# A change to a kernel

A Trainium2 kernel in raw Bass. Each change is traced through the code before it is run; then its result is given, and at the end why.

## The inputs

From the reference program:

~~~python
D_MODEL = 2048
BATCH = 1
SEQ = 256
DEPTH = 2
HEAD_DIM = 128
N_MIX_HEADS = D_MODEL // HEAD_DIM
A_HEADS = 3 * N_MIX_HEADS // 4
A_WIDTH = A_HEADS * HEAD_DIM
B_GROUPS = N_MIX_HEADS - A_HEADS
B_GROUP_DIM = HEAD_DIM
B_WIDTH = B_GROUPS * B_GROUP_DIM
EVEN_IN_WIDTH = 3 * A_WIDTH + B_WIDTH
DILATED_CONFIGS = ((128, 1), (512, 4), (2048, 16))
C_HEADS = D_MODEL // (2 * HEAD_DIM)
C_QK_WIDTH = C_HEADS * 2 * HEAD_DIM
C_V_DIM = 2 * HEAD_DIM
ODD_IN_WIDTH = 2 * C_QK_WIDTH + C_HEADS * C_V_DIM
D_FF = 4 * D_MODEL
NUM_BUCKETS = 32
MAX_DISTANCE = 1024
BIAS_HEADS = A_HEADS + C_HEADS
Q_BLOCK = 128
NORM_EPS = 1e-6
NEG_INF = -1e30
N_EVEN = (DEPTH + 1) // 2
N_ODD = DEPTH // 2
kernel_name = "hybrid_dilated_fourier_diffattn_encoder"
_drawn_inputs = setup_inputs
def setup_inputs(seed: int = 0) -> dict:
    key = jax.random.key(seed)
    ks = jax.random.split(key, 20)
    f32 = jnp.float32
    nrm = lambda k, shape, s: jax.random.normal(k, shape, f32) * s
    return {
        'x': nrm(ks[0], (BATCH, SEQ, D_MODEL), 1.0),
        'norm_mix_g': 1.0 + nrm(ks[1], (DEPTH, D_MODEL), 0.02),
        'norm_ffn_g': 1.0 + nrm(ks[2], (DEPTH, D_MODEL), 0.02),
        'norm_final_g': 1.0 + nrm(ks[3], (D_MODEL,), 0.02),
        'rel_bias_table': nrm(ks[4], (NUM_BUCKETS, BIAS_HEADS), 0.3),
        'w_in_even': nrm(ks[5], (N_EVEN, D_MODEL, EVEN_IN_WIDTH), D_MODEL ** -0.5),
        'w_fnet': nrm(ks[6], (N_EVEN, B_GROUPS, B_GROUP_DIM, B_GROUP_DIM), B_GROUP_DIM ** -0.5),
        'w_out_even': nrm(ks[7], (N_EVEN, D_MODEL, D_MODEL), D_MODEL ** -0.5),
        'w_qkv_odd': nrm(ks[8], (N_ODD, D_MODEL, ODD_IN_WIDTH), D_MODEL ** -0.5),
        'lambda_q1': nrm(ks[9], (N_ODD, HEAD_DIM), 0.1),
        'lambda_k1': nrm(ks[10], (N_ODD, HEAD_DIM), 0.1),
        'lambda_q2': nrm(ks[11], (N_ODD, HEAD_DIM), 0.1),
        'lambda_k2': nrm(ks[12], (N_ODD, HEAD_DIM), 0.1),
        'subln_g': 1.0 + nrm(ks[13], (N_ODD, C_V_DIM), 0.02),
        'w_out_odd': nrm(ks[14], (N_ODD, D_MODEL, D_MODEL), D_MODEL ** -0.5),
        'w_ff1': nrm(ks[15], (DEPTH, D_MODEL, D_FF), D_MODEL ** -0.5),
        'w_ff2': nrm(ks[16], (DEPTH, D_FF, D_MODEL), 0.5 * D_FF ** -0.5),
    }
def setup_inputs(seed=0):
    import zlib
    import numpy as np
    out = dict(_drawn_inputs(seed))
    spreads = {}
    factors = {'norm_mix_g': 3.287,
     'norm_ffn_g': 3.589,
     'norm_final_g': 8.68,
     'lambda_q1': 3.092,
     'subln_g': 35.814,
     'lambda_q2': 3.531}
    for name, (base, spread) in spreads.items():
        noise = np.random.default_rng([zlib.crc32(name.encode()), seed]).standard_normal(out[name].shape)
        drawn = base * np.exp(spread * noise) if base else spread * noise
        out[name] = __import__('jax').numpy.asarray(drawn.astype(out[name].dtype))
    for name, factor in factors.items():
        out[name] = (out[name] * factor).astype(out[name].dtype)
    return out
~~~

## The kernel

This version passes the check below. Parts that the changes do not touch are left out, as marked.

~~~python
from contextlib import ExitStack
import math
import numpy as np
import concourse.bass as bass
from concourse import mybir
F32 = mybir.dt.float32
F32R = mybir.dt.float32r
ALU = mybir.AluOpType
ACT = mybir.ActivationFunctionType
AX_X = mybir.AxisListType.X
P = 128
D = 2048
SEQ = 256
KT = D // P
QT = SEQ // P
A_HEADS, GROUPS, C_HEADS = 12, 4, 8
HEADS = A_HEADS + C_HEADS
BUCKETS = 32
FF_CHUNKS = 4
EPS = 1e-6
SCALE = 1.0 / math.sqrt(P)
# ... lines 22 to 29 left out
COL_GROUPS = D // WIDE
# ... lines 31 to 34 left out
CHUNK_OF = {lo: c for c, (lo, hi) in enumerate(CHUNKS)}
WARM = 9
# ... lines 37 to 43 stand in the diff
    return U_QKV1 + 4 + 6 * min(h, LEAN1) + 4 * max(h - LEAN1, 0)
U_OUT0 = OPEN + 3 * A_HEADS
U_FF0 = U_OUT0 + KT
U_QKV1 = U_FF0 + 2 * KT * FF_CHUNKS
U_OUT1 = U_QKV1 + 6 * C_HEADS
U_FF1 = U_OUT1 + KT
UNITS = U_FF1 + 2 * KT * FF_CHUNKS
MIX_HEAD0 = A_HEADS - GROUPS
W_FF0 = 2 * A_HEADS + GROUPS
# ... lines 53 to 66 left out
G_OUT1 = G_FF0 + COL_GROUPS * FF_CHUNKS
G_FF1 = G_OUT1 + COL_GROUPS
G_LAST = G_FF1 + COL_GROUPS * (FF_CHUNKS - 1)
# ... lines 70 to 83 left out
def trunk(nc, first_x, x_fm, x_tok, opening, weights, final_gain, subln, lambdas, positions, w_fnet,
          channel_dft, position_dft, identity, out):
    ctx = ExitStack()
    with ctx:
# ... lines 88 to 123 left out
        ident = sb("ident", [P, P])
# ... lines 125 to 139 left out
        probs = logits
# ... lines 141 to 152 left out
        row_inv = sb("row_inv", [P, 2, QT])
        lam_inv = sb("lam_inv", [P, QT])
        part0, o_norm = pos_dft[:, 0, :, :], pos_dft[:, 1, :, :]
        attn = sb("attn", [P, QT, SEQ])
        attn_t = sb("attn_t", [P, 2, QT, SEQ], F32R)
# ... lines 158 to 163 stand in the diff
        o_sum, o_mean, o_inv = (o_stats[:, i, :] for i in range(3))
        acc = [pb(f"acc{i}", [P, 2 * SEQ]) for i in range(2)]
# ... lines 166 to 178 left out
        attn_store = nc.dram_tensor("attn_store", (P, 2 * SEQ), F32, kind="Internal").ap()
# ... lines 180 to 205 left out
        pt_ready, pt_copied, pt_split = sem("pt_ready"), sem("pt_copied"), sem("pt_split")
        attn_blocked, attn_stored, attn_turned = sem("attn_blocked"), sem("attn_stored"), sem("attn_turned")
# ... lines 208 to 225 left out
        def load_bias(eng, landed, line_head, first, last):
            for t in range(QT):
                src = bass.AP(bias_line.tensor, line_head * LINE + P * t, [[1, P], [LINE, last - first], [1, SEQ]])
                eng.dma_start(bias[:, first:last, t, :], src).then_inc(landed, 16)
        def store_rows(eng, t, lo, hi):
            eng.dma_start(out.rearrange("(t p) d -> p t d", p=P)[:, t, lo:hi], y[:, t, lo:hi]).then_inc(y_stored, 16)
# ... lines 232 to 242 stand in the diff
            return source.rearrange("p t (a j c) -> p t a j c", a=QT, j=QUADS)
        def turned_tile(flat, j):
            return flat.rearrange("p (i t a r) -> p a t i r", i=QUADS, t=QT, a=QT)[:, j, :, :, :]
        def turned_rows(flat, kt):
            return turned_tile(flat, kt)[:, ::-1, ::-1, ::-1]
        def token_blocks(tile):
            return tile.rearrange("p (t i r) -> p t i r", t=QT, i=QUADS)
        def out_of(h, j):
            return turned_tile(turned_out, j) if h < VECTOR1 else attn_flat[:, j * SEQ:(j + 1) * SEQ]
        def head_out(tile, h):
            return token_blocks(tile) if h < VECTOR1 else tile
# ... lines 254 to 289 left out
        def _(pool):
# ... lines 291 to 294 left out
            pool.dma_start(ident[:], identity).then_inc(small_landed, 16)
# ... lines 296 to 310 left out
            def exchange_attn(n):
                k = vector_turns(n)
# ... lines 313 to 319 stand in the diff
                spread_quadrants(attn_store, turned_attn, attn_turned)
            def exchange_output(h):
# ... lines 322 to 328 left out
                spread_quadrants(out_store, turned_out, out_turned)
            def output_inverse(h):
# ... lines 331 to 336 stand in the diff
                if h < VECTOR1:
                    exchange_attn(A_HEADS + h)
                output_inverse(h)
                if h < VECTOR1:
# ... lines 341 to 349 left out
        def _(act):
# ... lines 351 to 364 left out
            def narrow(u, w, o=0, ow=0, before=(), first=(), second=()):
                for step in before:
                    step()
                split_hi(2 * u + 4, o)
                for step in first:
                    step()
                copy_cross(u, w, o, ow)
                split_hi(2 * u + 5, o)
                for step in second:
                    step()
            def quarter(u, o=0, before=(), first=(), second=(), split=True):
                for step in before:
                    step()
                if split:
                    split_hi(2 * u + 4, o)
                for step in first:
                    step()
                if split:
                    split_hi(2 * u + 5, o)
                for step in second:
                    step()
# ... lines 386 to 404 left out
            def values_hi(layer, group, count):
# ... lines 406 to 417 left out
            def exps(m, s, heads_before):
                def step():
                    act.wait_ge(neg_ready, s + 1)
                    act.wait_ge(attn_ready, QT * heads_before)
                    for t in range(QT):
                        act.activation(probs[:, m, t, :], logits[:, m, t, :], ACT.Exp, bias=neg_max[:, m, t:t + 1],
                                       accum_out=row_sum[:, m, t:t + 1]).then_inc(exp_done, 1)
                return step
            def copy_attn(n):
                def step():
                    act.wait_ge(o_ready, n)
                    if by_vector(n):
                        act.wait_ge(attn_turned, 16 * QUADS * (vector_turns(n) + 1))
                        for kt in range(QT):
                            ins = act.activation(token_blocks(attn_t[:, 0, kt, :]), turned_rows(turned_attn, kt), ACT.Copy)
                        ins.then_inc(pt_copied, 1)
                    else:
                        act.wait_ge(pt_ready, tensor_turns(n) + 1)
                        act.activation(attn_t[:, 0, :, :], ps_attn_t[:, :, ::-1], ACT.Copy).then_inc(pt_copied, 1)
                return step
# ... lines 438 to 476 left out
            def copy_maps():
                act.wait_ge(map_ready, 1)
                act.activation(ch_map[:, :, 0, :], ps_o[:].rearrange("p (g e) -> p g e", g=GROUPS), ACT.Copy)
                act.activation(ch_map[:, :, 1, :], attn_flat.rearrange("p (g e) -> p g e", g=GROUPS), ACT.Copy
# ... lines 481 to 484 left out
            def hi_att0(h):
                def step():
                    act.wait_ge(o_ready, h + 1)
                    act.activation(mid[:, h, 0:SEQ], ps_o[:, 0:SEQ], ACT.Copy).then_inc(mid_hi, 1)
                return step
            def copy_mixed(g):
                def step():
                    act.wait_ge(mix1_ready, g + 1)
                    act.wait_ge(mix2_ready, g)
                    act.activation(mixed[:, 0, :], ps_scores[1][:, 0, :], ACT.Copy).then_inc(mix_copied, 1)
                return step
            def hi_mix(g):
                def step():
                    act.wait_ge(mix2_ready, g + 1)
                    act.activation(mid[:, A_HEADS + g, 0:SEQ], ps_aux[:, 0:SEQ], ACT.Copy).then_inc(mid_hi, 1)
                return step
            for h in range(A_HEADS):
                u, w, g = head0_unit(h), head0_narrow(h), h - MIX_HEAD0
                if h == 0:
                    narrow(u, w, before=[values_hi(0, 0, 0)])
# ... lines 505 to 513 stand in the diff
                    last = h % V_HEADS0 == V_HEADS0 - 1
                    group = h // V_HEADS0 + 1
                    quarter(u + 2, first=[exps(0, h, h)],
                            second=([copy_maps, exp_lambdas] if h == 0 else []) +
                            ([values_hi(0, group, group)] if last else []))
            def wide_stage(u0, g0, n, last=()):
                for g in range(COL_GROUPS):
                    for q in range(4):
                        u = u0 + 4 * g + q
                        if g == 0:
                            quarter(u, **last[q])
                        elif q == 0:
                            quarter(u, first=[squares(n, g0 + g - 1, g - 1)])
                        elif q == 1:
                            quarter(u, first=[turned_hi(n, g - 1)])
                        else:
# ... lines 530 to 536 stand in the diff
                def step():
                    act.wait_ge(inv_ready, (N_FFN0, N_FFN1)[J >= UP_GROUPS] + 1)
                    act.wait_ge(hidden_turned, QUADS * J + QUADS * oJ)
# ... lines 540 to 557 left out
            def up_group(J, u, g, m, n, o=0, oJ=0, om=0):
                start = [squares(n, groups_before(n) - 1, COL_GROUPS - 1)] if n is not None else []
                before = [turned_hi(n, COL_GROUPS - 1)] if n is not None else []
                if g:
                    before = [hi_hidden(J - 1, g - 1, oJ)]
# ... lines 563 to 573 left out
            def o_squares(h):
                def step():
                    act.wait_ge(o_ready, A_HEADS + h + 1)
                    if h:
                        act.wait_ge(osq_done, QT * h)
                    else:
                        act.wait_ge(sq_done, SQUARES * (N_MIX1 + 1))
                    for t in range(QT):
                        act.activation(o_sq[:, t, :], ps_o[:, t * SEQ:(t + 1) * SEQ], ACT.Square,
                                       accum_out=o_sum[:, t:t + 1]).then_inc(osq_done, 1)
                return step
            def hi_att1(h):
                def step():
                    if h < VECTOR1:
                        act.wait_ge(out_turned, 16 * QUADS * (h + 1))
                    else:
                        act.wait_ge(ot_ready, h - VECTOR1 + 1)
                    for j in range(2):
                        act.activation(head_out(mid[:, 2 * h + j, 0:SEQ], h), out_of(h, j), ACT.Copy,
                                       scale=sub_gain[:, j:j + 1]).then_inc(mid_hi, 1)
                return step
# ... lines 595 to 597 left out
            quarter(U_QKV1 + 3, second=[values_hi(1, 0, 3)])
            for h in range(C_HEADS):
                u, w, n, s = head1_unit(h), head1_narrow(h), A_HEADS + h, A_HEADS + 2 * h
                lean_before = h - 1 >= LEAN1
                last_values = [values_hi(1, VALUES_LAST, 3 + VALUES_LAST)] if h == LEAN1 else []
                if h == 0:
                    narrow(u, w)
# ... lines 605 to 627 stand in the diff
                        dict(before=[o_squares(end)], first=[hi_att1(end)]), none))
            feed_forward(act, 1, up_group, down_group)
            for g in range(COL_GROUPS):
                for q in range(4):
# ... lines 632 to 634 left out
                    elif g and q == 0:
                        first = [squares(N_FINAL, G_LAST + g - 1, g - 1)]
                    quarter(u, first=first, split=u + 2 < UNITS)
            last = COL_GROUPS - 1
            for t, rows in enumerate(Y_ACT):
                act.wait_ge(x_done, QT * (G_LAST + last) + t + 1)
                square_tokens(SQUARES * N_FINAL + QT * last + t, t, last)
                act.wait_ge(inv_ready, N_FINAL + t + 1)
                act.wait_ge(y_gained, QT * last)
# ... lines 644 to 648 left out
        def _(dve):
# ... lines 650 to 654 left out
            def narrow(u, w, evac, o=0, before=(), first=(), second=()):
                for step in before:
                    step()
                split_lo(2 * u + 4, o)
                for step in first:
                    step()
                evac()
                split_lo(2 * u + 5, o)
                for step in second:
                    step()
            def quarter(u, o=0, before=(), first=(), second=(), split=True):
                for step in before:
                    step()
                if split:
                    split_lo(2 * u + 4, o)
                for step in first:
                    step()
                if split:
                    split_lo(2 * u + 5, o)
                for step in second:
                    step()
# ... lines 676 to 694 left out
            def fourier_part(w, g):
                def step():
# ... lines 697 to 699 left out
                    dve.scalar_tensor_tensor(u_t, summed, 1.0, rstd[:], ALU.mult, ALU.mult).then_inc(scaled, 1)
# ... lines 701 to 707 left out
            def lo_gx(n, k, source, hi_to):
                dve.wait_ge(gx_hi, KT * n + hi_to + 1)
                dve.scalar_tensor_tensor(gx[:, k, SEQ:], source, gain[:, n, bass.ts(k, 1)],
                                         gx[:, k, 0:SEQ].bitcast(F32), ALU.mult, ALU.subtract).then_inc(gx_ready, 1)
# ... lines 712 to 717 left out
            def turn_x(n, group, g, i):
                def step():
# ... lines 720 to 722 left out
                    elif n == N_FFN0:
                        dve.wait_ge(mix1_ready, GROUPS)
# ... lines 725 to 758 left out
            def values_lo(layer, group, count):
                def step():
                    for t in range(QT):
                        v = v_of(group)
                        dve.wait_ge(v_hi_ready, QT * count + t + 1)
                        dve.scalar_tensor_tensor(v[:, 1, t, :], v_banks[layer][t], rstd_col[:, t:t + 1],
                                                 v[:, 0, t, :].bitcast(F32), ALU.mult, ALU.subtract
                                                 ).then_inc(v_split, 1)
                return step
            def score_rows(m, s, exps_before, head):
                def step():
# ... lines 770 to 775 stand in the diff
                    dve.tensor_reduce(row_max[:, m, :], logits[:, m, :, :], AX_X, ALU.max).then_inc(max_done, 1)
                    dve.wait_ge(max_done, s + 1)
                    dve.tensor_scalar(neg_max[:, m, :], row_max[:, m, :], -1.0, None, ALU.mult
                                      ).then_inc(neg_ready, 1)
                return step
            def lo_attn(n):
                def step():
                    dve.wait_ge(pt_copied, n + 1)
                    if by_vector(n):
                        for kt in range(QT):
                            ins = dve.tensor_tensor(token_blocks(attn_t[:, 1, kt, :]), turned_rows(turned_attn, kt),
                                                    token_blocks(attn_t[:, 0, kt, :].bitcast(F32)), ALU.subtract)
                        ins.then_inc(pt_split, 1)
                    else:
                        dve.tensor_tensor(attn_t[:, 1, :, :], ps_attn_t[:, :, ::-1], attn_t[:, 0, :, :].bitcast(F32),
                                          ALU.subtract).then_inc(pt_split, 1)
                return step
# ... lines 793 to 797 left out
            dve.tensor_scalar(gx[:, 0, 0:SEQ], summed, gain[:, N_MIX0, 0:1], None, ALU.mult).then_inc(gx_hi, 1)
# ... lines 799 to 803 left out
            dve.tensor_tensor(lam_prod[:], lam_in[:, 0:4:2], lam_in[:, 1:4:2], ALU.mult).then_inc(lam_steps, 1)
            dve.tensor_scalar(sub_gain[:], sub_gain_in[:], 1.0 - LAMBDA_INIT, None, ALU.mult).then_inc(lam_steps, 1)
# ... lines 806 to 825 left out
            def normalise(h):
                def step():
                    dve.wait_ge(exp_done, QT * (h + 1))
                    if h:
# ... lines 830 to 839 stand in the diff
                def step():
                    k = vector_turns(n)
# ... lines 842 to 848 stand in the diff
                def step():
                    dve.wait_ge(mid_hi, MADE0[tile] + 1)
# ... lines 851 to 853 left out
            def lo_att0(h):
                return lo_part(h, ps_o[:, 0:SEQ])
            def lo_mix(g):
                return lo_part(A_HEADS + g, ps_aux[:, 0:SEQ])
# ... lines 858 to 862 left out
            for h in range(A_HEADS):
# ... lines 864 to 866 left out
                to_q, to_k = heads_part(w, q, 2 * h, SCALE), heads_part(w + 1, k, 2 * h + 1)
                if h == 0:
                    narrow(u, w, to_q, before=[values_lo(0, 0, 0)], first=[token_rstd(N_MIX0)])
# ... lines 870 to 881 stand in the diff
                    last = h % V_HEADS0 == V_HEADS0 - 1
                    group = h // V_HEADS0 + 1
                    quarter(u + 2, first=softmax, second=[values_lo(0, group, group)] if last else [])
            def wide_stage(u0, g0, n, banks, last):
                for g in range(COL_GROUPS):
                    for q in range(4):
                        u, group = u0 + 4 * g + q, g0 + g
                        if g == 0 and q < 3:
                            quarter(u, **last[q])
                        elif q == 3:
                            quarter(u, first=[add_group(u, group, g, banks), turn_x(n, group, g, 0)],
                                    second=[turn_x(n, group, g, 1)])
                        elif q == 0:
                            quarter(u, first=[turn_x(n, group - 1, g - 1, 2)], second=[turn_x(n, group - 1, g - 1, 3)])
                        elif q == 1:
# ... lines 897 to 899 left out
            def norm_end(n):
                group, g = groups_before(n) - 1, COL_GROUPS - 1
                return (dict(first=[token_stats(n), turn_x(n, group, g, 2)], second=[turn_x(n, group, g, 3)]),
# ... lines 903 to 909 stand in the diff
                    dve.wait_ge(squared, QT * (J + 1) + QT * oJ)
                    if J % UP_GROUPS:
# ... lines 912 to 927 left out
            def hidden_end(J, g, m, oJ=0, om=0):
                return (dict(first=[turn_hidden(J, m, 2, oJ, om)], second=[turn_hidden(J, m, 3, oJ, om)]),
                        dict(first=[lo_hidden(g, m, om)]))
            def up_group(J, u, g, m, n, o=0, oJ=0, om=0):
# ... lines 932 to 934 left out
                elif n is not None:
# ... lines 936 to 950 left out
            def combine(h):
                def step():
# ... lines 953 to 955 left out
                    dve.reciprocal(row_inv[:], row_sum[:]).then_inc(soft_steps, 1)
# ... lines 957 to 963 left out
                    if h and by_vector(A_HEADS + h - 1):
                        dve.wait_ge(attn_blocked, vector_turns(A_HEADS + h))
                    else:
                        dve.wait_ge(pt_ready, tensor_turns(A_HEADS + h))
                    for t in range(QT):
                        dve.scalar_tensor_tensor(attn[:, t, :], probs[:, 1, t, :], lam_inv[:, t:t + 1],
                                                 part0[:, t, :], ALU.mult, ALU.add).then_inc(attn_ready, 1)
                return step
            def head_norm(h):
                def step():
# ... lines 974 to 979 left out
                    elif h:
                        dve.wait_ge(ot_ready, h - VECTOR1)
                    for t in range(QT):
                        dve.tensor_scalar(o_norm[:, t, :], ps_o[:, t * SEQ:(t + 1) * SEQ], o_inv[:, t:t + 1], None,
                                          ALU.mult).then_inc(onorm_ready, 1)
                return step
            def lo_att1(h):
                def step():
                    dve.wait_ge(mid_hi, MID_ATT1 + 2 * (h + 1))
                    for j in range(2):
                        lo, hi = head_out(mid[:, 2 * h + j, SEQ:], h), head_out(mid[:, 2 * h + j, 0:SEQ], h).bitcast(F32)
                        source = out_of(h, j)
                        for part in range(QT) if h < VECTOR1 else (slice(0, SEQ),):
                            ins = dve.scalar_tensor_tensor(lo[:, part], source[:, part], sub_gain[:, j:j + 1], hi[:, part],
                                                           ALU.mult, ALU.subtract)
                        ins.then_inc(mid_ready, 1)
                return step
            def turn_output(h):
                def step():
                    dve.wait_ge(onorm_ready, QT * (h + 1))
                    if h:
                        dve.wait_ge(out_stored, 16 * h)
                    dve.transpose(blocks_out(out_blocks), blocks_in(o_norm)).then_inc(out_blocked, 1)
                return step
            def scores1(m, h):
                return score_rows(m, A_HEADS + 2 * h + m, QT * A_HEADS + 4 * h, h)
# ... lines 1006 to 1009 left out
            quarter(U_QKV1 + 3, second=[values_lo(1, 0, 3)])
            dve.wait_ge(bias_second, 16 * QT)
            dve.wait_ge(lam_steps, 4)
            for h in range(C_HEADS):
                u, w, n = head1_unit(h), head1_narrow(h), 2 * A_HEADS + 4 * h
                lean_before = h - 1 >= LEAN1
                to_qa, to_ka = heads_part(w, q, n, SCALE), heads_part(w + 1, k, n + 1)
                to_qb, to_kb = heads_part(w + 2, q, n + 2, SCALE), heads_part(w + 3, k, n + 3)
                last_values = [values_lo(1, VALUES_LAST, 3 + VALUES_LAST)] if h == LEAN1 else []
                if h == 0:
                    narrow(u, w, to_qa, first=[token_rstd(N_MIX1)])
# ... lines 1021 to 1044 stand in the diff
                        dict(before=[head_norm(end)], first=[lo_att1(end)])))
            dve.wait_ge(qk_ready, 2 * A_HEADS + 4 * C_HEADS)
            feed_forward(dve, 1, up_group, down_group)
            end = hidden_end(2 * UP_GROUPS - 1, COL_GROUPS - 1, MID_FF1 + KT * FF_CHUNKS - TILES)
            def gained(t, g):
                dve.wait_ge(x_done, QT * (G_LAST + g) + t + 1)
                dve.tensor_tensor(y[:, t, columns(g)], x[:, t, columns(g)], gain_row[:, columns(g)], ALU.mult
# ... lines 1052 to 1058 left out
            for g in range(COL_GROUPS):
                for part in range(4):
# ... lines 1061 to 1063 left out
                    elif u < UNITS - 2:
                        quarter(u, first=[add_group(u, G_LAST + g, g, ffn_banks)] if part == 3 else [],
                                second=[gain_group(g - 1)] if g and part == 0 else [])
            last = COL_GROUPS - 1
            for t in range(QT):
                dve.wait_ge(*((first_rows_done, G_LAST + COL_GROUPS), (last_rows_done, 1))[t])
                dve.tensor_tensor(x[:, t, columns(last)], x[:, t, columns(last)], ffn_banks[last][t], ALU.add
                                  ).then_inc(x_done, 1)
                gained(t, last)
                dve.wait_ge(sq_done, SQUARES * N_FINAL + QT * last + t + 1)
# ... lines 1074 to 1076 left out
                dve.wait_ge(y_gained, QT * last + t + 1)
# ... lines 1078 to 1082 left out
        def _(pe):
            def narrow_half(n, w, kts, o=0, hooks=None):
                hooks = hooks or {}
# ... lines 1086 to 1099 left out
            def narrow(u, w, o=0, ow=0, hooks=({}, {})):
                if w > 1:
                    pe.wait_ge(acc_free, w - 1 + ow)
                narrow_half(2 * u, w, FIRST, o, hooks[0])
                narrow_half(2 * u + 1, w, SECOND, o, hooks[1])
# ... lines 1105 to 1122 left out
            def quarter(u, q, operand, banks, done, o=0, free=(), tiles=None, middle=(), late=(), after=(),
                        order=range(KT)):
                for part in range(2):
                    if tiles is not None:
                        ready, count = tiles
                        pe.wait_ge(ready, count + 4 * q + 2 * part + 2)
                    wide_half(2 * u + part, part, q, operand, banks, o, free if part == q == 0 else (),
                              late if part else (), done if part == 1 and q == 3 else None, order)
                    for step in after if part else middle:
                        step()
# ... lines 1133 to 1143 left out
            def spread(n):
                def step():
                    pe.wait_ge(inv_ready, n + 1)
                    for t in range(QT):
                        ins = pe.matmul(spread_bank[(N_MIX0, N_MIX1).index(n)][:, t * P:(t + 1) * P],
                                        rstd_col[:, t:t + 1].to_broadcast([P, P]), ident[:], start=True, stop=True)
# ... lines 1150 to 1155 left out
            def scores(m, qk, read):
                def step():
                    pe.wait_ge(qk_ready, qk)
                    if read:
                        pe.wait_ge(scores_read, read)
                    for t in range(QT):
                        ins = split_matmul(ps_scores[m][:, t, :], lambda a: q_t[:, a, t * P:(t + 1) * P],
                                           lambda b: k_t[:, b, :], True, True)
                    ins.then_inc(scores_ready, 1)
                return step
            def turn_attn(n):
                def step():
                    pe.wait_ge(attn_ready, QT * (n + 1))
                    if n == 0:
                        pe.wait_ge(map_copied, 1)
                    elif n <= A_HEADS:
                        pe.wait_ge(pt_split, n)
                    else:
                        pe.wait_ge(mid_ready, MID_ATT1 + 2 * (n - A_HEADS))
# ... lines 1175 to 1181 stand in the diff
                def step():
                    group, part = h // V_HEADS0, h % V_HEADS0
# ... lines 1184 to 1188 left out
                    for kt in range(QT):
                        ins = split_matmul(ps_o[:, 0:SEQ], lambda a: v[:, a, kt, part * P:(part + 1) * P],
                                           lambda b: attn_t[:, b, kt, :], kt == 0, kt == QT - 1)
                    ins.then_inc(o_ready, 1)
                return step
            def mix_channels(g):
# ... lines 1195 to 1205 left out
            def mix_positions(g):
# ... lines 1207 to 1238 left out
            for kt in range(KT):
                w, w_rest = hi_open[:, kt % OPEN_RING, :], lo_open[:, kt % OPEN_RING, :]
                hi, lo = ([gx[:, kt, a * SEQ + t * P:a * SEQ + (t + 1) * P] for t in range(QT)] for a in range(2))
                pe.wait_ge(gx_hi, kt + 1)
                pe.wait_ge(open_hi, kt + 1)
                for t in range(QT):
                    pe.matmul(v_banks[0][t], hi[t], w, start=kt == 0, stop=False)
                pe.wait_ge(gx_ready, kt + 1)
                for t in range(QT):
                    pe.matmul(v_banks[0][t], lo[t], w, start=False, stop=False)
                pe.wait_ge(open_lo, kt + 1)
                for t in range(QT):
                    ins = pe.matmul(v_banks[0][t], hi[t], w_rest, start=False, stop=kt == KT - 1)
                    if t == 0 and kt == KT - 1:
                        ins.then_inc(v_first_done, 1)
                ins.then_inc(open_used, 1)
                if kt == 1:
                    bias_rows()
            pe.wait_ge(small_landed, 16 * 3)
            for h in range(A_HEADS):
                u, w, g = head0_unit(h), head0_narrow(h), h - MIX_HEAD0
                if h == 0:
                    narrow(u, w, hooks=({}, {4: [token_sums]}))
# ... lines 1262 to 1278 stand in the diff
                    for q in range(4):
                        u, tiles = u0 + 4 * g + q, (mid_ready, m) if g == 0 else None
                        extra = hooks[q] if g == 0 else none
# ... lines 1282 to 1294 left out
            wide_stage(U_OUT0, G_OUT0, out_banks,
                       ((bank_read(v_split, QT * A_HEADS // V_HEADS0), narrow_free(W_FF0 - 1)),
                        (bank_read(scores_read, A_HEADS), bank_read(mix_copied, GROUPS)),
                        both(QT * (G_OUT0 + 1)), both(QT * (G_OUT0 + 2))),
                       MID_ATT0, (dict(late=[mix_channels(GROUPS - 1), turn_attn(A_HEADS - 1)], after=[mix_positions(GROUPS - 1)]),
                                  dict(middle=[attend0(A_HEADS - 1)]), none, none), ORDER0)
# ... lines 1301 to 1325 left out
            def attend1(h):
# ... lines 1327 to 1339 left out
            def turn_output(h):
                def step():
                    pe.wait_ge(onorm_ready, QT * (h + 1))
                    for j in range(2):
                        for t in range(QT):
                            ins = pe.transpose(attn_flat[:, j * SEQ + t * P:j * SEQ + (t + 1) * P],
                                               o_norm[:, t, j * P:(j + 1) * P], ident[:])
                    ins.then_inc(ot_ready, 1)
                return step
            def scores1(m, h):
                return scores(m, 2 * A_HEADS + 4 * h + 2 * m + 2, A_HEADS + 2 * h)
            def values1(group, u, q, **hooks):
                values_quarter(1, group, 3 + group if group else 0, u, q, **hooks)
# ... lines 1353 to 1358 left out
            values1(0, U_QKV1 + 2, 2, tiles=tiles, after=[spread(N_MIX1)])
            values1(0, U_QKV1 + 3, 3, tiles=tiles)
            for h in range(C_HEADS):
                u, w = head1_unit(h), head1_narrow(h)
                lean_before = h - 1 >= LEAN1
                if h == 0:
                    narrow(u, w)
# ... lines 1366 to 1372 stand in the diff
                if lean_before:
# ... lines 1374 to 1380 stand in the diff
                    values1(group_v, u + 4, part, middle=[scores1(1, h)])
                    values1(group_v, u + 5, part + 1)
            end = C_HEADS - 1
            wide_stage(U_OUT1, G_OUT1, out_banks,
# ... lines 1385 to 1387 left out
                       MID_ATT1, (dict(middle=[scores1(1, end)]),
                                  dict(late=[turn_attn(HEADS - 1)], after=[attend1(end)]),
                                  dict(after=[turn_output(end)]), none))
            feed_forward(pe, 1, up_group, down_group)
            wide_stage(UNITS - KT, G_LAST, ffn_banks, last_free(G_LAST), MID_FF1 + KT * (FF_CHUNKS - 1))
# ... lines 1393 to 1405 left out
def feed_forward(eng, layer, up_group, down_group):
    u0, g0 = (U_FF0, U_FF1)[layer], (G_FF0, G_FF1)[layer]
    m0, j0 = (MID_FF0, MID_FF1)[layer], layer * UP_GROUPS
    def up(chunk, c=0):
        u, m, J = u0 + 2 * KT * chunk, m0 + KT * chunk, j0 + COL_GROUPS * chunk
        n = (N_FFN0, N_FFN1)[layer]
        for g in range(COL_GROUPS):
            up_group(J + g, u + 4 * g, g, m + TILES * g, n if chunk == g == 0 else None,
                     2 * KT * c, COL_GROUPS * c, KT * c)
    def down(chunk, c=0):
        u, m = u0 + 2 * KT * chunk + KT, m0 + KT * (chunk + 1) - TILES
        G, J = g0 + COL_GROUPS * chunk, j0 + COL_GROUPS * (chunk + 1) - 1
        for g in range(COL_GROUPS):
# ... lines 1419 to 1427 stand in the diff
        return list(w.reshape(KT, P, w.shape[1] // P, P).transpose(2, 1, 0, 3).reshape(-1, P, KT * P))
    def group(w, col, order=range(KT)):
# ... lines 1430 to 1433 left out
    def mlp(w1, w2):
        parts = []
        for c in range(FF_CHUNKS):
# ... lines 1437 to 1448 left out
    for h in range(C_HEADS):
        units += [t[2 * h], t[n + 2 * h], t[2 * h + 1], t[n + 2 * h + 1]]
        if h < LEAN1:
# ... lines 1452 to 1476 left out
    return onehot, a_head_row, channel, position, np.eye(P, dtype=np.float32)
# ... lines 1478 to 1507 left out
~~~

## The check

Each version is built for the chip and then run in the instruction-level simulator with its race detector on. The run must end, and the outputs must be finite and agree with the reference within bounds. A version can fail by a data race, a semaphore race, a deadlock, NaN or inf, wrong values, a read of memory that it has not written, or a refusal by the build. The simulator fills memory that was never written with NaN and refuses most reads of bytes that still belong to an earlier tile.

## Change 1, to the kernel above

~~~diff
--- before.py
+++ after.py
@@ -37,7 +37,7 @@
 V_HEADS0, V_HEADS1 = 4, 2
 LEAN1 = C_HEADS - V_HEADS1
 VALUES_LAST = C_HEADS // V_HEADS1 - 1
-VECTOR1 = LEAN1
+VECTOR0, VECTOR1 = A_HEADS - 2, LEAN1
 def head0_unit(h):
     return OPEN + 3 * h
 def head1_unit(h):
@@ -158,6 +158,7 @@
         hidden_tok = bias[:, C_HEADS:C_HEADS + 2, :, :].rearrange("p a t k -> p a (t k)")
         hidden_blocks = hidden_tok.rearrange("p t (k j c) -> p t k j c", j=QUADS, c=QUAD)
         turned_attn = sb("turned_attn", [P, 2 * SEQ])
+        attn_blocks0 = attn[:].rearrange("p t k -> p (t k)")
         attn_blocks1, out_blocks, turned_out = (bias[:, C_HEADS + i, :, :].rearrange("p t k -> p (t k)") for i in range(3))
         o_sq = mixed
         o_stats = sb("o_stats", [P, 3, QT])
@@ -232,11 +233,13 @@
         def columns(g):
             return slice(g * WIDE, (g + 1) * WIDE)
         def by_vector(n):
-            return A_HEADS <= n < A_HEADS + VECTOR1
+            return 0 < n <= VECTOR0 or A_HEADS <= n < A_HEADS + VECTOR1
         def vector_turns(n):
-            return min(max(n - A_HEADS, 0), VECTOR1)
+            return min(max(n - 1, 0), VECTOR0) + min(max(n - A_HEADS, 0), VECTOR1)
         def tensor_turns(n):
             return n - vector_turns(n)
+        def attn_of(n):
+            return probs[:, 0, :, :] if n < A_HEADS else attn[:]
         def blocks_out(flat):
             return flat.rearrange("p (j t a r) -> p t a j r", j=QUADS, t=QT, a=QT)
         def blocks_in(source):
@@ -313,7 +316,7 @@
                 pool.wait_ge(attn_blocked, k + 1)
                 if k:
                     pool.wait_ge(attn_turned, 16 * QUADS * k)
-                pool.dma_start(attn_store, attn_blocks1).then_inc(attn_stored, 16)
+                pool.dma_start(attn_store, attn_blocks0 if n < A_HEADS else attn_blocks1).then_inc(attn_stored, 16)
                 pool.wait_ge(attn_stored, 16 * (k + 1))
                 if n:
                     pool.wait_ge(pt_split, n)
@@ -331,6 +334,8 @@
                 pool.wait_ge(omean_ready, h + 1)
                 pool.tensor_tensor(o_inv, o_mean, minus_half[:], ALU.pow).then_inc(oinv_ready, 1)
             token_inverse(N_MIX0)
+            for n in range(1, VECTOR0 + 1):
+                exchange_attn(n)
             token_inverse(N_FFN0)
             token_inverse(N_MIX1)
             for h in range(C_HEADS):
@@ -505,9 +510,8 @@
                     narrow(u + 1, w + 1)
                 else:
                     mixing = g > 0
-                    narrow(u, w, first=[copy_mixed(g - 1)] if mixing else [],
-                           second=[copy_attn(h - 1)] + ([hi_mix(g - 1)] if mixing else []))
-                    narrow(u + 1, w + 1, second=[hi_att0(h - 1)])
+                    narrow(u, w, second=([hi_att0(h - 2)] if h > 1 else []) + ([copy_mixed(g - 1)] if mixing else []))
+                    narrow(u + 1, w + 1, second=([hi_mix(g - 1)] if mixing else []) + [copy_attn(h - 1)])
                 if g >= 0:
                     narrow(u + 2, w + 2, first=[exps(0, h, h)])
                 else:
@@ -530,7 +534,8 @@
                             quarter(u)
             none = dict()
             wide_stage(U_OUT0, G_OUT0, N_FFN0,
-                       (dict(first=[copy_mixed(GROUPS - 1), copy_attn(A_HEADS - 1)], second=[hi_mix(GROUPS - 1)]),
+                       (dict(first=[hi_att0(A_HEADS - 2), copy_mixed(GROUPS - 1), copy_attn(A_HEADS - 1)],
+                             second=[hi_mix(GROUPS - 1)]),
                         dict(first=[hi_att0(A_HEADS - 1)]), none, none))
             load_bias(act, bias_second, A_HEADS, 0, C_HEADS)
             def rectify(J, u, oJ, o):
@@ -605,23 +610,26 @@
                     narrow(u + 1, w + 1)
                     narrow(u + 2, w + 2, first=[exps(0, s, n)])
                 elif not lean_before:
-                    narrow(u, w, second=[copy_attn(n - 1)])
-                    narrow(u + 1, w + 1)
-                    narrow(u + 2, w + 2, before=[o_squares(h - 1)], first=[exps(0, s, n)], second=last_values)
+                    narrow(u, w)
+                    narrow(u + 1, w + 1, first=[copy_attn(n - 1)])
+                    narrow(u + 2, w + 2, first=[exps(0, s, n)])
                 else:
-                    narrow(u, w, first=[exps(1, s - 1, n - 1)], second=[hi_att1(VECTOR1 - 1)])
+                    narrow(u, w, first=[exps(1, s - 1, n - 1)])
                     narrow(u + 1, w + 1, second=[copy_attn(n - 1)])
                     narrow(u + 2, w + 2, first=[exps(0, s, n)])
                 if lean_before:
-                    narrow(u + 3, w + 3, before=[o_squares(h - 1)], second=[hi_att1(h - 1)])
+                    narrow(u + 3, w + 3, before=[o_squares(h - 1)], second=[hi_att1(h - 2), hi_att1(h - 1)])
+                elif h:
+                    narrow(u + 3, w + 3, before=[o_squares(h - 1)], second=last_values)
                 else:
                     narrow(u + 3, w + 3)
                 if h < LEAN1:
                     last = h % V_HEADS1 == V_HEADS1 - 1
                     group_v = h // V_HEADS1 + 1
-                    quarter(u + 4, first=[exps(1, s + 1, n)], second=[hi_att1(h - 1)] if h else [])
+                    quarter(u + 4, first=[exps(1, s + 1, n)])
                     now = last and h < LEAN1 - 1
-                    quarter(u + 5, second=[values_hi(1, group_v, 3 + group_v)] if now else [])
+                    quarter(u + 5, second=([hi_att1(h - 1)] if h else []) +
+                            ([values_hi(1, group_v, 3 + group_v)] if now else []))
             end = C_HEADS - 1
             wide_stage(U_OUT1, G_OUT1, N_FFN1,
                        (dict(first=[exps(1, A_HEADS + 2 * end + 1, HEADS - 1)]), dict(first=[copy_attn(HEADS - 1)]),
@@ -770,6 +778,11 @@
                     dve.wait_ge(scores_ready, s + 1)
                     if exps_before:
                         dve.wait_ge(exp_done, exps_before)
+                    if 0 < s < A_HEADS:
+                        if by_vector(s - 1):
+                            dve.wait_ge(attn_blocked, vector_turns(s))
+                        else:
+                            dve.wait_ge(pt_ready, tensor_turns(s))
                     dve.tensor_tensor(logits[:, m, :, :], ps_scores[m][:], bias[:, head, :, :], ALU.add
                                       ).then_inc(scores_read, 1)
                     dve.wait_ge(scores_read, s + 1)
@@ -830,10 +843,8 @@
                         dve.wait_ge(attn_ready, QT * h)
                     dve.reciprocal(row_inv[:, 0, :], row_sum[:, 0, :]).then_inc(soft_steps, 1)
                     dve.wait_ge(soft_steps, h + 1)
-                    if h:
-                        dve.wait_ge(pt_ready, h)
                     for t in range(QT):
-                        dve.tensor_scalar(attn[:, t, :], probs[:, 0, t, :], row_inv[:, 0, t:t + 1], None, ALU.mult
+                        dve.tensor_scalar(probs[:, 0, t, :], probs[:, 0, t, :], row_inv[:, 0, t:t + 1], None, ALU.mult
                                           ).then_inc(attn_ready, 1)
                 return step
             def turn_attn(n):
@@ -842,7 +853,7 @@
                     dve.wait_ge(attn_ready, QT * (n + 1))
                     if k:
                         dve.wait_ge(attn_stored, 16 * k)
-                    dve.transpose(blocks_out(attn_blocks1), blocks_in(attn[:])
+                    dve.transpose(blocks_out(attn_blocks0 if n < A_HEADS else attn_blocks1), blocks_in(attn_of(n))
                                   ).then_inc(attn_blocked, 1)
                 return step
             def lo_part(tile, source):
@@ -870,12 +881,12 @@
                     narrow(u + 1, w + 1, to_k)
                     dve.wait_ge(bias_first, 16 * QT)
                 else:
-                    narrow(u, w, to_q, second=[lo_attn(h - 1)] + ([lo_mix(g - 1)] if g > 0 else []) +
+                    narrow(u, w, to_q, second=([lo_att0(h - 2)] if h > 1 else []) +
                            ([negative_lambda] if h == 1 else []))
-                    narrow(u + 1, w + 1, to_k, second=[lo_att0(h - 1)])
+                    narrow(u + 1, w + 1, to_k, second=([lo_mix(g - 1)] if g > 0 else []) + [lo_attn(h - 1)])
                 if h == BIAS_FIRST:
                     dve.wait_ge(bias_rest, 16 * QT)
-                softmax = [score_rows(0, h, QT * h, h), normalise(h)]
+                softmax = [score_rows(0, h, QT * h, h), normalise(h)] + ([turn_attn(h)] if by_vector(h) else [])
                 if g >= 0:
                     narrow(u + 2, w + 2, fourier_part(w + 2, g), first=softmax)
                 else:
@@ -903,7 +914,7 @@
                         dict(first=[turned_lo(n, g)]))
             none = dict()
             wide_stage(U_OUT0, G_OUT0, N_FFN0, out_banks,
-                       (dict(first=[lo_attn(A_HEADS - 1)], second=[lo_mix(GROUPS - 1)]),
+                       (dict(first=[lo_att0(A_HEADS - 2), lo_attn(A_HEADS - 1)], second=[lo_mix(GROUPS - 1)]),
                         dict(first=[lo_att0(A_HEADS - 1)]), none))
             def turn_hidden(J, m, i, oJ=0, om=0):
                 def step():
@@ -1021,24 +1032,25 @@
                     narrow(u + 1, w + 1, to_ka)
                     narrow(u + 2, w + 2, to_qb, first=[scores1(0, h)])
                 elif not lean_before:
-                    narrow(u, w, to_qa, second=[lo_attn(A_HEADS + h - 1)])
-                    narrow(u + 1, w + 1, to_ka)
-                    narrow(u + 2, w + 2, to_qb, before=[head_norm(h - 1)], first=[scores1(0, h)],
-                           second=[turn_output(h - 1)] + last_values)
+                    narrow(u, w, to_qa)
+                    narrow(u + 1, w + 1, to_ka, first=[lo_attn(A_HEADS + h - 1)])
+                    narrow(u + 2, w + 2, to_qb, first=[scores1(0, h)])
                 else:
-                    narrow(u, w, to_qa, first=[scores1(1, h - 1), combine(h - 1)], second=[lo_att1(VECTOR1 - 1)])
+                    narrow(u, w, to_qa, first=[scores1(1, h - 1), combine(h - 1)])
                     narrow(u + 1, w + 1, to_ka, second=[lo_attn(A_HEADS + h - 1)])
                     narrow(u + 2, w + 2, to_qb, first=[scores1(0, h)])
                 if lean_before:
-                    narrow(u + 3, w + 3, to_kb, before=[head_norm(h - 1)], second=[lo_att1(h - 1)])
+                    narrow(u + 3, w + 3, to_kb, before=[head_norm(h - 1)], second=[lo_att1(h - 2), lo_att1(h - 1)])
+                elif h:
+                    narrow(u + 3, w + 3, to_kb, before=[head_norm(h - 1)], second=[turn_output(h - 1)] + last_values)
                 else:
                     narrow(u + 3, w + 3, to_kb)
                 if h < LEAN1:
                     last = h % V_HEADS1 == V_HEADS1 - 1
                     group_v = h // V_HEADS1 + 1
-                    quarter(u + 4, first=[scores1(1, h), combine(h), turn_attn(A_HEADS + h)],
-                            second=[lo_att1(h - 1)] if h else [])
-                    quarter(u + 5, second=[values_lo(1, group_v, 3 + group_v)] if last and h < LEAN1 - 1 else [])
+                    quarter(u + 4, first=[scores1(1, h), combine(h), turn_attn(A_HEADS + h)])
+                    quarter(u + 5, second=([lo_att1(h - 1)] if h else []) +
+                            ([values_lo(1, group_v, 3 + group_v)] if last and h < LEAN1 - 1 else []))
             end = C_HEADS - 1
             wide_stage(U_OUT1, G_OUT1, N_FFN1, out_banks,
                        (dict(first=[scores1(1, end), combine(end)]), dict(before=[lo_attn(HEADS - 1)]),
@@ -1175,7 +1187,7 @@
                     for kt in range(QT):
                         for t in range(QT):
                             ins = pe.transpose(ps_attn_t[:, kt, t * P:(t + 1) * P],
-                                               attn[:, t, kt * P:(kt + 1) * P], ident[:])
+                                               attn_of(n)[:, t, kt * P:(kt + 1) * P], ident[:])
                     ins.then_inc(pt_ready, 1)
                 return step
             def attend0(h):
@@ -1262,17 +1274,21 @@
                     narrow(u + 1, w + 1, hooks=({4: [spread(N_MIX0)]}, {4: [group_maps]}))
                     pe.wait_ge(line_copied, 1)
                 elif g > 0:
-                    narrow(u, w, hooks=({}, {4: [mix_channels(g - 1), turn_attn(h - 1)], 8: [mix_positions(g - 1)]}))
-                    narrow(u + 1, w + 1, hooks=({}, {4: [attend0(h - 1)]}))
+                    narrow(u, w, hooks=({}, {8: [mix_channels(g - 1)]}))
+                    narrow(u + 1, w + 1, hooks=({8: [mix_positions(g - 1)]}, {}))
+                elif h == 1:
+                    narrow(u, w, hooks=({}, {4: [turn_attn(0)]}))
+                    narrow(u + 1, w + 1)
                 else:
-                    narrow(u, w, hooks=({}, {4: [turn_attn(h - 1)]}))
-                    narrow(u + 1, w + 1, hooks=({}, {4: [attend0(h - 1)]}))
+                    narrow(u, w)
+                    narrow(u + 1, w + 1)
+                attend = [attend0(h - 1)] if h else []
                 if g >= 0:
-                    narrow(u + 2, w + 2, hooks=({8: [scores(0, 2 * h + 2, h)]}, {}))
+                    narrow(u + 2, w + 2, hooks=({8: [scores(0, 2 * h + 2, h)]}, {8: attend}))
                 else:
                     group = h // V_HEADS0 + 1
                     values_quarter(0, group, group, u + 2, h % V_HEADS0,
-                                   middle=[scores(0, 2 * h + 2, h)] + ([lambda_sums] if h == 0 else []))
+                                   middle=[scores(0, 2 * h + 2, h)] + ([lambda_sums] if h == 0 else []), after=attend)
             none = dict()
             def wide_stage(u0, g0, banks, free, m, hooks=(none,) * 4, order=range(KT)):
                 for g in range(COL_GROUPS):
@@ -1366,7 +1382,7 @@
                     narrow(u + 1, w + 1)
                 elif not lean_before:
                     narrow(u, w)
-                    narrow(u + 1, w + 1, hooks=({}, {8: [attend1(h - 1)]}))
+                    narrow(u + 1, w + 1)
                 else:
                     narrow(u, w, hooks=({8: [scores1(1, h - 1)]}, {}))
                     narrow(u + 1, w + 1, hooks=({}, {4: [turn_attn(A_HEADS + h - 1)]}))
@@ -1374,7 +1390,7 @@
                     narrow(u + 2, w + 2, hooks=({8: [scores1(0, h)]}, {8: [attend1(h - 1)]}))
                     narrow(u + 3, w + 3, hooks=({}, {8: [turn_output(h - 1)]}))
                 else:
-                    narrow(u + 2, w + 2, hooks=({8: [scores1(0, h)]}, {}))
+                    narrow(u + 2, w + 2, hooks=({8: [scores1(0, h)]}, {8: [attend1(h - 1)] if h else []}))
                     narrow(u + 3, w + 3)
                 if h < LEAN1:
                     group_v, part = h // V_HEADS1 + 1, 2 * (h % V_HEADS1)
@@ -1419,9 +1435,9 @@
             down_group(u + 4 * g, G + g, g, J, m, 2 * KT * c, COL_GROUPS * c, KT * c)
     up(0)
     down(0)
-    with eng.Fori(0, FF_CHUNKS - 2) as c:
-        up(1, c)
-        down(1, c)
+    for chunk in range(1, FF_CHUNKS - 1):
+        up(chunk)
+        down(chunk)
     up(FF_CHUNKS - 1)
 def weight_units(w_in, w_out0, ff1, ff2, w_qkv, w_out1):
     def tiles(w):
~~~

### Trace

1. The diff in order.
- Constants: VECTOR0 = 10, VECTOR1 = 6.
- `attn_blocks0` is a flat view of `attn`.
- `by_vector` and `vector_turns` are widened, and `attn_of(n)` picks `probs[:, 0]` in layer 0.
- Pool stores `attn_blocks0` for n < 12 and runs `exchange_attn(1..10)`.
- ACT layer 0: `hi_att0` moves a head later; `copy_mixed`, `hi_mix` and `copy_attn` move. ACT layer 1: `copy_attn`, `o_squares`, `hi_att1` and `last_values` move.
- DVE: `score_rows` gains a wait, `normalise` works in place and loses its `pt_ready` wait, `turn_attn` serves layer 0, and the steps move as on ACT.
- PE: `turn_attn` reads `attn_of(n)`, and the attend, mix and turn hooks move.
- `feed_forward`: `Fori` becomes a Python loop.

2. Counts. `by_vector` is true for n = 1..10 and 12..17. `vector_turns`: n=1 gives 0, n=2 gives 1, n=10 gives 9, n=11 and n=12 give 10, n=13 gives 11, n=18 gives 16. `tensor_turns`: n=0 gives 0, n=1 gives 1, n=11 gives 1, n=12 gives 2, n=18 gives 2, n=19 gives 3. PE turns must therefore be 0, 11, 18, 19. The hooks call 0 (h==1), 11 (out stage), 18 (lean h=7) and 19 (layer 1's out stage), so `pt_ready` reaches 1, 2, 3, 4. DVE turns are 1..10 from `softmax` and 12..17 from `quarter(u + 4)`. Pool exchanges match both lists.

3. Can `score_rows` overwrite weights still being turned, since `probs = logits`? For s=1 it waits `pt_ready` >= 1, which is turn 0 on PE. For s=2 it waits `attn_blocked` >= 1, and for s=11 it waits >= 10. The wait skips s=12, although turn 11 reads `probs[:, 0]` on PE. DVE has already run `lo_attn(11)`, which waits `pt_copied` 12; ACT gives that after `pt_ready` >= 2. Ordered.

4. In-place `normalise`: reads and writes are the same addresses, so the Trainium skill's partial-overlap hazard for two-port modes does not arise. It waits `exp_done` 2(h+1). `turn_attn(h)` then waits `attn_ready` 2(h+1), which gives the same-engine wait that the skill's VectorE page demands for read after write.

5. `attn` as block buffer. Turn 1 has k=0 and no store pending; layer 0 no longer writes `attn` in the printed `normalise`. Turn 2 waits `attn_stored` 16, and turn 10 waits 144. Pool's store of n waits `attn_blocked` k+1, and for DRAM reuse it waits `attn_turned` 64k. Does `combine(0)` write `attn` before store 10 has read it? DVE's `lo_attn(10)` waits `pt_copied` 11, which follows ACT's wait on `attn_turned` 640, which follows Pool's wait on `attn_stored` 160. Ordered. In layer 1, `combine(1)` waits `attn_blocked` 11, and `combine(7)` waits `pt_ready` 3, the value left by turn 18.

6. `turned_attn` reuse: exchange n waits `pt_split` n, so head n-1's ACT and DVE reads are over; n=12 waits 12, with k=10. `attn_t`: `copy_attn(n)` waits `o_ready` n, so the previous attend has read it. Only one exchange at a time adds to `attn_turned`, so no count mixes two rounds. The consumer for n=1 wants 64, for n=10 wants 640, and for n=12 wants 704.

7. Shapes: `probs[:, 0, :, :]` is [128, 2, 256], just as `attn[:]` is; `blocks_in` splits 256 into a, j, c, and `blocks_out` takes 512 flat columns. Both DVE operands lie in SBUF. Reversal in `turned_rows` matches `ps_attn_t[:, :, ::-1]`, the form used for tensor turns in both layers.

8. Does the order in which `mid` tiles are made still agree with `MADE0`? Old: att0..att7, mix0, att8, mix1, att9, mix2, att10, mix3, att11. New: head 8 makes att6; head 9 makes att7, mix0; head 10 att8, mix1; head 11 att9, mix2; the stage att10, mix3, att11. The sequence is identical on both ACT and DVE, so `mid_hi` and `mid_ready` keep their meaning.

9. Cycles in layer 0. For head 9, PE runs `mix_channels(0)` in unit u, ACT `copy_mixed(0)` at the end of u, PE `mix_positions(0)` early in u+1, and ACT/DVE the mix parts and then attn 8 at the end of u+1. `attend0(8)` comes in u+2's second half, after `scores`. `hi_att0(7)` at head 9 needs `o_ready` 8, issued at head 8. In the out stage, ACT's `hi_att0(10)` needs `o_ready` 11, given by `attend0(10)` at the end of head 11, before the mix and turn of the late hooks. Each wait points backwards. The exact `ps_o` wait in `attend0` is left out; its natural producer, `lo_att0(h-2)`, runs in unit u, before the attend in u+2.

10. Values. `attend0(2)` now falls beside the production of group 1 at head 3. The old code also read group 0 for head 3 after that production, so groups cannot share one buffer; at head 7 group 2 is made while group 1 is read, and head 3's attend is long past. The body of `v_of` is left out.

11. Layer 1. For h=1, copy and lo parts come in u+1, scores in u+2's first half, `attend1(0)` in its second, the norm and output turn in u+3, and `hi_att1(0)` at u+5. Pool does the output exchange before exchanging the next attention, whose turn is at u+4, so it is not held. Head 6 has no u+5, so att1(5) is made at head 7's u+3, then att1(6); order is kept. PE's `turn_attn(19)` waits `MID_ATT1` + 14, which that supplies. Group 3's values at head 6's u+3 precede `attend1(6)` at head 7.

12. Is the unrolled loop equivalent? `up(1, c)` adds 32c units, 4c groups and 16c tiles; for chunk 2 the direct constants add the same. Weight units and semaphore targets are unchanged. Other engines' weight issue is left out, but its counts see the same increments.

13. Nothing printed fails. The riskiest new access is head 12's score write into `probs[:, 0]` after PE turn 11, closed by `lo_attn(11)` waiting `pt_copied` 12. Residual risk lies in the omitted waits of `attend0`, the mix steps and `values_hi`. The forecast is a pass.

Verdict before the run: it passes the check (chance of passing: 84 in 100).

### Result

The version deadlocked.

~~~text
DeadlockException: Deadlock detected!
simulate(): machine quiescent with 32 timeline(s) still parked — deadlock:
  core 0 I-14897: parked on SemWait { wait: SyncWait { sync_type: semaphore, id: 142, ant_name: Some("mid_ready"), wait_mode: sem_ge_imm, wait_value: Some(92), wait_reg: None }, receive_overhead_ns: 29 }
  core 0 I-18911: parked on SemWait { wait: SyncWait { sync_type: semaphore, id: 132, ant_name: Some("lo_ready"), wait_mode: sem_ge_reg, wait_value: None, wait_reg: Some("SP_tmp_104") }, receive_overhead_ns: 0 }
  core 0 I-2386: parked on SemWait { wait: SyncWait { sync_type: semaphore, id: 133, ant_name: Some("w_used"), wait_mode: sem_ge_imm, wait_value: Some(452), wait_reg: None }, receive_overhead_ns: 4 }
  core 0 I-379: parked on SemWait { wait: SyncWait { sync_type: semaphore, id: 179, ant_name: Some("omean_ready"), wait_mode: sem_ge_imm, wait_value: Some(7), wait_reg: None }, receive_overhead_ns: 35 }
  core 0 I-381: parked on D
~~~

## Trying a fix

The wait for `mid_ready` >= 92 is likely PE's `turn_attn(18)`: the base `MID_ATT1` is 16 mixer tiles plus 64 feed-forward tiles, and 2 * (18 - 12) adds 12. PE runs it in head 7's u+1. The change moved `lo_att1(5)`, which gives counts 91 and 92, from head 7's u to its u+3. Before u+3, DVE must pass `lo_attn(18)`, which needs `pt_copied` from ACT's `copy_attn(18)`, which needs `pt_ready` 3 from that same PE turn. That closes a cycle. Pool's `omean_ready` 7 is head 6's inverse, so output exchange 5 is over. The message is cut at its last line. Both engines must make att1(5) before copying attention 18. Unit u does so and keeps PE's PSUM guard intact. Turn 19's count 94 comes from u+3 and needs no mend.

~~~diff
--- before.py
+++ after.py
@@ -615,9 +615,9 @@
                     narrow(u + 2, w + 2, first=[exps(0, s, n)])
                 else:
-                    narrow(u, w, first=[exps(1, s - 1, n - 1)])
+                    narrow(u, w, first=[exps(1, s - 1, n - 1)], second=[hi_att1(VECTOR1 - 1)])
                     narrow(u + 1, w + 1, second=[copy_attn(n - 1)])
                     narrow(u + 2, w + 2, first=[exps(0, s, n)])
                 if lean_before:
-                    narrow(u + 3, w + 3, before=[o_squares(h - 1)], second=[hi_att1(h - 2), hi_att1(h - 1)])
+                    narrow(u + 3, w + 3, before=[o_squares(h - 1)], second=[hi_att1(h - 1)])
                 elif h:
                     narrow(u + 3, w + 3, before=[o_squares(h - 1)], second=last_values)
@@ -1037,9 +1037,9 @@
                     narrow(u + 2, w + 2, to_qb, first=[scores1(0, h)])
                 else:
-                    narrow(u, w, to_qa, first=[scores1(1, h - 1), combine(h - 1)])
+                    narrow(u, w, to_qa, first=[scores1(1, h - 1), combine(h - 1)], second=[lo_att1(VECTOR1 - 1)])
                     narrow(u + 1, w + 1, to_ka, second=[lo_attn(A_HEADS + h - 1)])
                     narrow(u + 2, w + 2, to_qb, first=[scores1(0, h)])
                 if lean_before:
-                    narrow(u + 3, w + 3, to_kb, before=[head_norm(h - 1)], second=[lo_att1(h - 2), lo_att1(h - 1)])
+                    narrow(u + 3, w + 3, to_kb, before=[head_norm(h - 1)], second=[lo_att1(h - 1)])
                 elif h:
                     narrow(u + 3, w + 3, to_kb, before=[head_norm(h - 1)], second=[turn_output(h - 1)] + last_values)
~~~

Head 7's unit u now supplies `mid_ready` 92 before PE needs it in u+1. Its input is ready: attend, norm and output turn of head 5 run in head 6's u+2 and u+3, and Pool's exchange 5 waits for nothing in head 7. Tile order stays att1(5), att1(6), each made once, so counts hold. The remaining risk is a race or a second stall in the last heads or the unrolled layer 1 feed-forward, which the deadlock hid. Chance of passing: 88 in 100.

The patched version passed the check.

The pass confirms that the cycle is gone; the patched version was not run on a chip. The patch cures it, giving up the later place for head 5's `hi_att1` and `lo_att1`. "Both engines must make att1(5) before copying attention 18" holds only while PE's wait stands: `out_of` reads `turned_out` for head 5, so a lower count might serve for turn 18. The lines that place `ps_attn_t` are left out. That exchange 5 "waits for nothing in head 7" rests partly on left-out lines: the parked wait for `omean_ready` 7 shows only that Pool had got past its code when head 7 stalled.

## Why change 1 failed

A wait is satisfiable only if its count is made by steps that do not themselves depend on what follows the wait. Here `pe.wait_ge(mid_ready, MID_ATT1 + 2 * (n - A_HEADS))` was protected before the change by `second=[lo_att1(VECTOR1 - 1)]` in unit u, with ACT's matching `hi_att1`. A chip would hang as well: the Trainium skill's page on debugging hangs names unsatisfiable semaphore waits as a cause.

The trace in hindsight. Step 11 went wrong. It said "Head 6 has no u+5, so att1(5) is made at head 7's u+3, then att1(6); order is kept", and then tested only "PE's `turn_attn(19)` waits `MID_ATT1` + 14". Order within `mid` was taken as enough; turn 18, which step 2 had already placed at head 7, was never given its number.

Putting n = 18 into the wait gives `MID_ATT1` + 12, and the DVE list for head 7 then shows the attention split in u+1 ahead of `lo_att1(h - 2)` in u+3.

Step 9 traced cycles for layer 0 only, so its "Each wait points backwards" does not cover layer 1. Step 13's "Nothing printed fails" is false. The recounted turns and semaphore values in steps 2, 3, 5, 6 and 8 stand.

To carry over. When a change moves the step that increments a semaphore later in an engine's program, put every consumer's index into its wait, boundary heads included, and check that the engine does not first wait on that consumer's result, directly or through another engine.
